# A change to a kernel

A Trainium2 kernel in raw Bass. Each change is traced through the code before it is run; then its result is given, and at the end why.

## The inputs

From the reference program:

~~~python
D_MODEL = 1024
BATCH = 1
SEQ = 256
DEPTH = 2
CHUNK = 64
Q_BLOCK = 128
D_FF = 2816
C_CONV = 512
CONV_WIDTH = 31
N_HEADS = 8
NOPE_DIM = 64
ROPE_DIM = 32
QK_DIM = NOPE_DIM + ROPE_DIM
V_DIM = 64
Q_LORA = 256
KV_LORA = 256
ROPE_THETA = 10000.0
EPS = 1e-6
D_IN = 2 * C_CONV + Q_LORA + KV_LORA + ROPE_DIM + 2 * D_MODEL
kernel_name = 'hybrid_conformer_mla_gated'
_drawn_inputs = setup_inputs
def setup_inputs(seed: int = 0) -> dict:
    key = jax.random.key(seed)
    ks = jax.random.split(key, 32)
    def nrm(k, shape, fan_in):
        return jax.random.normal(k, shape, jnp.float32) * fan_in ** -0.5
    def gain(k, shape):
        return 1.0 + 0.05 * jax.random.normal(k, shape, jnp.float32)
    def small(k, shape, s):
        return s * jax.random.normal(k, shape, jnp.float32)
    x = jax.random.normal(ks[0], (BATCH, SEQ, D_MODEL), jnp.float32)
    offset = jax.random.randint(ks[1], (BATCH, 1), 0, 1024, dtype=jnp.int32)
    positions = offset + jnp.arange(SEQ, dtype=jnp.int32)[None, :]
    return {
        'x': x,
        'positions': positions,
        'ffn1_norm': gain(ks[2], (DEPTH, D_MODEL)),
        'ffn1_w_gate': nrm(ks[3], (DEPTH, D_MODEL, D_FF), D_MODEL),
        'ffn1_w_up': nrm(ks[4], (DEPTH, D_MODEL, D_FF), D_MODEL),
        'ffn1_w_down': nrm(ks[5], (DEPTH, D_FF, D_MODEL), D_FF),
        'mix_norm': gain(ks[6], (DEPTH, D_MODEL)),
        'w_in': nrm(ks[7], (DEPTH, D_MODEL, D_IN), D_MODEL),
        'gate_bias': small(ks[8], (DEPTH, 2, D_MODEL), 0.1),
        'conv_w': nrm(ks[9], (DEPTH, CONV_WIDTH, C_CONV), CONV_WIDTH),
        'conv_b': small(ks[10], (DEPTH, C_CONV), 0.02),
        'conv_ln_g': gain(ks[11], (DEPTH, C_CONV)),
        'conv_ln_b': small(ks[12], (DEPTH, C_CONV), 0.02),
        'w_conv_out': nrm(ks[13], (DEPTH, C_CONV, D_MODEL), C_CONV),
        'cq_norm': gain(ks[14], (DEPTH, Q_LORA)),
        'ckv_norm': gain(ks[15], (DEPTH, KV_LORA)),
        'w_uq': nrm(ks[16], (DEPTH, Q_LORA, N_HEADS * QK_DIM), Q_LORA),
        'w_ukv': nrm(ks[17], (DEPTH, KV_LORA, N_HEADS * (NOPE_DIM + V_DIM)), KV_LORA),
        'q_norm': gain(ks[18], (DEPTH, QK_DIM)),
        'k_norm': gain(ks[19], (DEPTH, QK_DIM)),
        'w_mla_out': nrm(ks[20], (DEPTH, N_HEADS * V_DIM, D_MODEL), N_HEADS * V_DIM),
        'w_out': nrm(ks[21], (DEPTH, D_MODEL, D_MODEL), D_MODEL),
        'ffn2_norm': gain(ks[22], (DEPTH, D_MODEL)),
        'ffn2_w_gate': nrm(ks[23], (DEPTH, D_MODEL, D_FF), D_MODEL),
        'ffn2_w_up': nrm(ks[24], (DEPTH, D_MODEL, D_FF), D_MODEL),
        'ffn2_w_down': nrm(ks[25], (DEPTH, D_FF, D_MODEL), D_FF),
    }
def setup_inputs(seed=0):
    import zlib
    import numpy as np
    out = dict(_drawn_inputs(seed))
    spreads = {}
    factors = {'gate_bias': 3.198,
     'conv_b': 2.993,
     'conv_ln_b': 6.404,
     'cq_norm': 8.0,
     'ckv_norm': 7.192,
     'q_norm': 8.0,
     'k_norm': 8.0}
    for name, (base, spread) in spreads.items():
        noise = np.random.default_rng([zlib.crc32(name.encode()), seed]).standard_normal(out[name].shape)
        drawn = base * np.exp(spread * noise) if base else spread * noise
        out[name] = __import__('jax').numpy.asarray(drawn.astype(out[name].dtype))
    for name, factor in factors.items():
        out[name] = (out[name] * factor).astype(out[name].dtype)
    return out
~~~

## The kernel

This version passes the check below. Parts that the changes do not touch are left out, as marked.

~~~python
from contextlib import ExitStack
import numpy as np
import concourse.bass as bass
from concourse import mybir
ALU = mybir.AluOpType
ACT = mybir.ActivationFunctionType
AX = mybir.AxisListType
F32 = mybir.dt.float32
F32R = mybir.dt.float32r
BF16 = mybir.dt.bfloat16
I32 = mybir.dt.int32
U16 = mybir.dt.uint16
P = 128
DEPTH = 2
D = 1024
SEQ = 256
TT = SEQ // P
KD = D // P
F = 2816
FC = 256
# ... lines 21 to 24 left out
H = 8
NOPE, ROPE, VD = 64, 32, 64
QK = NOPE + ROPE
# ... lines 28 to 36 left out
UNIT = 4 * PR
RAW = 3
RING = 6
# ... lines 40 to 86 left out
V_LG = V_CB + CT
V_LB = V_LG + CT
V_CQ = V_LB + CT
V_CKV = V_CQ + 2
V_QK = V_CKV + 2
# ... lines 92 to 112 left out
def trunk(nc, a):
    with ExitStack() as ctx:
        def sb(name, shape, dt=F32):
            return ctx.enter_context(nc.sbuf_tensor(name, shape, dt))
        def sem(name):
            return ctx.enter_context(nc.semaphore(name))
        raw = sb("raw", [P, RAW, UNIT])
        whi = sb("whi", [P, RING, UNIT], F32R)
        wlo = sb("wlo", [P, RING, UNIT], F32R)
        x = sb("x", [P, TT, D])
        hThi = sb("hThi", [P, KD, SEQ], F32R)
        hTlo = sb("hTlo", [P, KD, SEQ], F32R)
# ... lines 125 to 141 left out
        fgain = sb("fgain", [P, 2, DEPTH, KD])
# ... lines 143 to 178 left out
        sgate = gates[:, 0, 0:TT * FC].rearrange("p (t f) -> p t f", t=TT)
# ... lines 180 to 188 left out
        bank = ctx.enter_context(nc.psum_tensor("bank", [P, 8, 512], F32))
        raw_landed = [sem(f"raw_landed{i}") for i in range(RAW)]
        whi_ready = sem("whi_ready")
        wlo_ready = sem("wlo_ready")
        unit_free = sem("unit_free")
        small_landed = sem("small_landed")
        x_landed = [sem(f"x_landed{t}") for t in range(TT)]
        x_first = sem("x_first")
        x_second = sem("x_second")
        gain_landed = sem("gain_landed")
        fgain_landed = [sem(f"fgain_landed{f}") for f in range(2)]
# ... lines 200 to 205 stand in the diff
        last_new = sem("last_new")
        bias_landed = sem("bias_landed")
        vec_landed = sem("vec_landed")
        vec_used = sem("vec_used")
        const_ready = sem("const_ready")
        dve_const = sem("dve_const")
# ... lines 212 to 218 left out
        ntr = sem("ntr")
        nhi = sem("nhi")
        nlo = sem("nlo")
# ... lines 222 to 302 left out
        wg = (a["ffn1_w_gate"], a["ffn2_w_gate"])
        wu = (a["ffn1_w_up"], a["ffn2_w_up"])
# ... lines 305 to 308 left out
        def unit_released(eng, l, u):
            eng.wait_ge(unit_free, l * U_LAYER + u + (RING + 1))
# ... lines 311 to 335 left out
        def per_turned(l, n, t, h):
            if (l, n) == (0, 0):
                return h * TT + t + 1
            return 2 * TT + 2 * (l * 3 + n - 1) + h + 1
        def norm_bank(l, n, t, h):
            return 6 + (t if (l, n) == (0, 0) else h)
# ... lines 342 to 348 left out
        def slot(u, n):
            return u % n
        def view(t, u0, n, k):
            return t[:, slot(u0, RING), 0:n].rearrange("p (k n) -> p k n", k=k)
# ... lines 353 to 358 left out
        def _(sp):
            def summed(l, u):
# ... lines 361 to 364 left out
                if name == "B22":
                    sp.wait_ge(sum_ready["T2"], per_block(l, f, c))
                    sp.wait_ge(sum_ready["T3"], per_block(l, f, c))
                elif name == "B21":
                    sp.wait_ge(sum_ready["T4"], per_block(l, f, c))
            def place(l, u, pairs):
                r = load_index(l, u)
                if r >= RAW:
                    before = loaded_unit(r - RAW)
                    sp.wait_ge(wlo_ready, before + 1)
                    summed(before // U_LAYER, before % U_LAYER)
                for dst, src in pairs:
                    sp.dma_start(dst, src).then_inc(raw_landed[r % RAW], 16)
            def gate_up(l, f, c, h):
                u = unit_gu(f, c, h)
                dst = raw[:, raw_slot(l, u), 0:2048].rearrange("p (k g n) -> p k g n", k=4, g=2)
                rows = slice(4 * h * P, 4 * (h + 1) * P)
                cols = slice(c * FC, (c + 1) * FC)
# ... lines 383 to 387 left out
            def chain_load(l, f, c, i):
                b = per_block(l, f, c) - 1
                if b % len(BLK) == 0:
                    if i == 0:
                        sp.wait_ge(sq_ready, per_norm(l, 2 * f, 1))
                    elif l or f:
                        sp.wait_ge(block_joined[1], nth_norm(l, 2 * f, 0) + 1)
                else:
                    last = unit_block(f, BLK[b % len(BLK) - 1], "T3" if i else "T4")
                    sp.wait_ge(wlo_ready, l * U_LAYER + last + 1)
                dst = chain[i].rearrange("p (k n) -> p k n", k=4)
                src = quarter_of((wg, wu)[i][f], l, c, 0)
                for k in (0, 2):
                    sp.dma_start(dst[:, k:k + 2, :], src[:, k:k + 2, :]).then_inc(chain_landed[i], 16)
            def lower_load(l, f, c, name):
                u = unit_block(f, c, name)
                dst = raw[:, raw_slot(l, u), 0:2048].rearrange("p (k n) -> p k n", k=4)
                src = quarter_of((wg if name == "B21" else wu)[f], l, c, 1)
                place(l, u, [(dst[:, k:k + 2, :], src[:, k:k + 2, :]) for k in (0, 2)])
            def down(l, f, c):
                u = unit_down(f, c)
                dst = raw[:, raw_slot(l, u), 0:2048].rearrange("p (k n) -> p k n", k=2)
                place(l, u, [
                    (dst[:, k, :], wd[f][l, c * FC + k * P:c * FC + (k + 1) * P, :]) for k in range(2)])
            def load_gain(l):
                unit_released(sp, l, unit_block(0, BLK[-1], "T4"))
                sp.dma_start(gain[:, :], norms[1][bass.ds(l, 1), :].to_broadcast([P, D])).then_inc(gain_landed, 16)
            def plane_turn(l, f, c):
                sp.wait_ge(planes_ready, per_turn(l, f, c) * TT)
                sp.wait_ge(joined, per_turn(l, f, c))
                sp.dma_start_transpose(turned[:, :, :], planes.rearrange("p b k t f -> p (b k t f)")
                                       ).then_inc(turned_landed, 16)
            def block_turn(g, h):
                sp.wait_ge(block_planes[h], g + 1)
                sp.dma_start_transpose(block_turned[h][:, :, :], block_words[h].bitcast(U16)).then_inc(block_landed[h], 16)
            def norm_turn(l, n, t):
                for h in range(2):
                    block_turn(nth_norm(l, n, t), h)
# ... lines 426 to 431 stand in the diff
                rows = slice((4 * h + 2 * q) * P, (4 * h + 2 * q + 2) * P)
                if u >= RAW:
                    sp.wait_ge(wlo_ready, u - RAW + 1)
                for g, w in enumerate((wg[0], wu[0])):
                    sp.dma_start(dst[:, 2 * q:2 * q + 2, g, :],
                                 w[0, rows, c * FC:(c + 1) * FC].rearrange("(k p) n -> p k n", p=P)).then_inc(landed, 16)
            def ffn(l, f):
                def first():
                    if l == 0 and f == 0:
# ... lines 441 to 447 stand in the diff
                            first_quarter(u, 0, first_landed[u])
                            first_quarter(u, 1, raw_landed[slot(u, RAW)])
                        for t in range(TT):
                            sp.dma_start(posi[:, t:t + 1], a["positions"][0, t * P:(t + 1) * P].unsqueeze(1)
                                         ).then_inc(small_landed, 16)
                    else:
                        gate_up(l, f, 0, 0)
# ... lines 455 to 460 left out
                first()
# ... lines 462 to 507 left out
            def block_of(l, u, w, r0, k, c0, n):
                dst = raw[:, raw_slot(l, u), 0:k * n].rearrange("p (k n) -> p k n", k=k)
# ... lines 510 to 513 left out
            for l in range(DEPTH):
# ... lines 515 to 518 left out
                sp.wait_ge(vec_used, l + 1)
                sp.dma_start(vec[:, :], a["vec"][l]).then_inc(vec_landed, 16)
                for n, w in enumerate((a["q_norm"], a["k_norm"])):
                    sp.dma_start(qkg[:, n, :], w[bass.ds(l, 1), NOPE:QK].to_broadcast([P, ROPE])).then_inc(vec_landed, 16)
# ... lines 523 to 541 left out
            sp.wait_ge(x_new, 6 * DEPTH + 1)
            sp.dma_start(a["out"][0, 0:P, :], x[:, 0, :]).then_inc(stored, 16)
            for h in range(2):
                sp.wait_ge(last_new, h + 1)
                sp.dma_start(a["out"][0, P:SEQ, h * 512:(h + 1) * 512], x[:, 1, h * 512:(h + 1) * 512]).then_inc(stored, 16)
            sp.wait_ge(gain_landed, 16 * DEPTH)
            sp.wait_ge(stored, 16 * 3)
        @block.gpsimd
        def _(pool):
# ... lines 551 to 603 left out
            for l in range(DEPTH):
# ... lines 605 to 650 left out
                def split(u):
                    n = USED[u]
                    pool.wait_ge(whi_ready, l * U_LAYER + u + 1)
                    nc.gpsimd.tensor_tensor(wlo[:, slot(u, RING), 0:n], raw[:, raw_slot(l, u), 0:n],
                                            whi[:, slot(u, RING), 0:n].bitcast(F32),
                                            ALU.subtract).then_inc(wlo_ready, 1)
# ... lines 657 to 664 left out
        def _(pe):
# ... lines 666 to 670 left out
            def keep_busy(n):
                for _ in range(n):
                    nc.tensor.matmul(bank[:, 3, :], zero[:, 0:P], zero[:, :], start=True, stop=True)
# ... lines 674 to 684 left out
            def norm(l, n, t):
# ... lines 686 to 689 left out
                for h in range(2):
                    if t:
                        pe.wait_ge(nlo, per_norm_half(l, n, 0, h))
# ... lines 693 to 696 left out
                    ins.then_inc(ntr, 1)
            def ffn(l, f):
                n = 2 * f
                def gate_up(c, t, between=None):
# ... lines 701 to 709 left out
                    for h in range(2):
                        if c == 0:
                            pe.wait_ge(nlo, per_norm_half(l, n, t, h))
# ... lines 713 to 718 left out
                        if t == 1:
                            ins.then_inc(unit_free, 1)
# ... lines 721 to 724 left out
                def block_product(c, name, b, lhs, start=True, stop=True):
# ... lines 726 to 730 left out
                    ins.then_inc(unit_free, 1)
                def mixed_T(h, t):
                    def of(k):
                        cols = slice(t * P, (t + 1) * P)
# ... lines 735 to 762 left out
                    block_product(c, "T3", 4, mixed_T(0, 1), start=False)
                    pe.wait_ge(gu_ready, per_gu(l, f, at6, 1))
                    block_product(c, "T4", 7, plain_T(1, 1))
                    down(c - 1, 0)
                    down(c - 1, 1)
                def first_turn(t, h):
                    pe.wait_ge((x_first, x_second)[t] if h == 0 else x_landed[t], 16)
                    if h:
                        pe.wait_ge(nlo, per_norm_half(0, 0, t, 0))
                    for k in range(4):
                        ins = nc.tensor.transpose(bank[:, norm_bank(0, 0, t, h), k * P:(k + 1) * P],
                                                  x[:, t, (4 * h + k) * P:(4 * h + k + 1) * P], ident[:, :])
                    ins.then_inc(ntr, 1)
                def first_products(t, h, q, between=None):
                    def term(left, right, first=False, last=False):
                        for k in (2 * q, 2 * q + 1):
                            ins = nc.tensor.matmul(bank[:, 4 + t, :], left[:, 4 * h + k, t * P:(t + 1) * P],
                                                   view(right, h, 2048, 4)[:, k, :],
                                                   start=first and (h, k) == (0, 0), stop=last and (h, k) == (1, 3))
                        return ins
                    pe.wait_ge(nhi, per_norm_half(0, 0, t, h))
                    if q == 0:
                        pe.wait_ge(first_hi, h + 1)
                    else:
                        pe.wait_ge(whi_ready, h + 1)
                    term(hThi, whi, first=True)
                    if t == 0:
                        pe.wait_ge(nlo, per_norm_half(0, 0, t, h))
                        term(hTlo, whi)
                    if between:
                        between()
                    if q == 0:
                        pe.wait_ge(first_lo, h + 1)
                    else:
                        unit_waits(pe, 0, h)
                    ins = term(hThi, wlo, last=t == 0)
                    if t == 1:
# ... lines 800 to 810 stand in the diff
                                first_turn(1, 1)
                                turn_factors(1)
                            elif (h, q) == (1, 1):
                                ins.then_inc(gu_done, 1)
                            ins = first_products(1, h, q)
                        ins.then_inc(unit_free, 1)
                def second_gate_up(t):
                    for h in range(2):
                        for k in range(4):
                            if t == 0 and k == 0:
                                pe.wait_ge(first_lo, 3 + h)
                            elif t == 0 and k == 2:
                                unit_waits(pe, 0, 2 + h)
                            ins = products(gu_bank(1, t), hT(4 * h + k, t), wt(2 + h, 2048, 4, k, slice(0, 2 * FC)),
                                           start=(h == 0 and k == 0), stop=(h == 1 and k == 3))
                        if t == 1:
                            ins.then_inc(unit_free, 1)
# ... lines 828 to 835 left out
                def down(c, t, last=False, between=None):
# ... lines 837 to 842 left out
                    for k, m in order:
                        if between and (k, m) == (1, 0):
                            between()
                        ins = products(bank[:, 2 * t + m, :], gT((c % 2) * 2 + k, t),
                                       wt(unit_down(f, c), 2048, 2, k, slice(m * 512, (m + 1) * 512)),
                                       start=(c == 0 and k == 0),
                                       stop=last and k == 1, skip=True)
                        if final and (k, m) == (1, 0):
                            ins.then_inc(last_half, 1)
                    if t == 1:
                        ins.then_inc(unit_free, 1)
                    elif last:
                        ins.then_inc(acc_done, 1)
# ... lines 856 to 862 stand in the diff
                        pe.wait_ge(fgain_ready, 2)
                    else:
                        gate_up(0, 0, between=lambda: norm(l, n, 1))
                        gate_up(0, 1)
                        for t in range(TT):
                            gate_up(1, t)
                def pair(c):
# ... lines 870 to 881 left out
                first()
# ... lines 883 to 898 left out
            def conv_in(l, j, base, b0, between=None):
                for g in range(2):
# ... lines 901 to 909 left out
                    ins.then_inc(unit_free, 1)
# ... lines 911 to 947 left out
            def rows_out(l, u, units, lhs, t, b0, done, between={}):
                for i in range(units):
# ... lines 950 to 958 left out
                    if t == 1:
                        ins.then_inc(unit_free, 1)
# ... lines 961 to 977 left out
            def mixer(l):
# ... lines 979 to 996 left out
                for t in range(TT):
# ... lines 998 to 1005 left out
                    ins.then_inc(unit_free if t else q_done, 1)
                for t in range(TT):
# ... lines 1008 to 1016 left out
                    ins.then_inc(unit_free if t else kv_done, 1)
                pe.wait_ge(q_ready, (l + 1) * 4)
                conv_in(l, 1, M_C23, 0)
                for u8 in range(8):
# ... lines 1021 to 1027 left out
                    for t in range(TT):
# ... lines 1029 to 1042 left out
                        if t == 1:
                            ins.then_inc(unit_free, 1)
# ... lines 1045 to 1060 left out
                for t in range(TT):
                    pe.wait_ge(gate_sum, l * 8 + (6 if t == 0 else 8))
                    rows_out(l, UM + M_MLA, 2, gT, t, 2 - 2 * t, mla_done,
                             between={0: lambda: out_half(0), 1: lambda: out_half(1)} if t == 0 else
# ... lines 1065 to 1075 left out
                rows_out(l, UM + M_CO, 2, hT, 0, 4, co_done,
                         between={0: lambda: conv_half(0), 1: lambda: conv_half(1)})
# ... lines 1078 to 1082 left out
                rows_out(l, UM + M_WO, 4, hT, 1, 2, acc_done,
                         between={0: lambda: second_tile(0), 2: lambda: second_tile(1)})
            pe.sem_inc(unit_free, RING)
            pe.wait_ge(dve_const, 1)
            keep_busy(4)
            pe.wait_ge(const_ready, 4)
            turn_factors(0)
            keep_busy(1)
# ... lines 1091 to 1095 left out
        def _(act):
            def rounded(l, u, src):
                act.wait_ge(unit_free, l * U_LAYER + u + 1)
                nc.scalar.activation(whi[:, slot(u, RING), 0:USED[u]], src, ACT.Copy).then_inc(whi_ready, 1)
            def split(l, u):
                raw_waits(act, l, u)
                rounded(l, u, raw[:, raw_slot(l, u), 0:USED[u]])
# ... lines 1103 to 1108 left out
                                     accum_out=ss[:, t:t + 1]).then_inc(sq_ready, 1)
            def first_split(u, q):
                if q == 0:
                    act.wait_ge(first_landed[u], 32)
                else:
                    raw_waits(act, 0, u)
                act.wait_ge(unit_free, u + 1)
# ... lines 1116 to 1121 stand in the diff
                for k in range(4 * h, 4 * h + 4):
                    ins = nc.scalar.activation(hThi[:, k, t * P:(t + 1) * P],
                                               bank[:, norm_bank(l, n, t, h), (k - 4 * h) * P:(k - 4 * h + 1) * P],
                                               ACT.Copy,
                                               scale=fgain[:, n // 2, l, k:k + 1])
                ins.then_inc(nhi, 1)
            def load_factors(f):
                act.dma_start(gain_rows[f], norms[2 * f].rearrange("l (k p) -> (l k) p", p=P)).then_inc(fgain_landed[f], 16)
            def factors(f):
                act.wait_ge(fgain_turned, f + 1)
                nc.scalar.activation(fgain[:, f, :, :].rearrange("p l k -> p (l k)"), bank[:, f, 0:DEPTH * KD],
                                     ACT.Copy).then_inc(fgain_ready, 1)
            def ffn_rounds(l, n, t):
                for h in range(2):
                    gained_round(l, n, t, h)
            def block_split(g, h, words):
                nc.scalar.activation(block_words[h].bitcast(U16).rearrange("p (b k f) -> p b k f", b=2, k=4),
                                     words.bitcast(U16).rearrange("p (k f b) -> p b k f", k=4, b=2),
                                     ACT.Copy).then_inc(block_planes[h], 1)
            def block_round(g, h, t, ready):
                act.wait_ge(block_joined[h], g + 1)
                nc.scalar.activation(hThi[:, 4 * h:4 * h + 4, t * P:(t + 1) * P],
                                     block_out[h].rearrange("p (k n) -> p k n", k=4), ACT.Copy).then_inc(ready, 1)
# ... lines 1145 to 1148 left out
            def block_gained(l, n, t):
                for h in range(2):
                    act.wait_ge(block_joined[h], nth_norm(l, n, t) + 1)
                    for k in range(4):
                        ins = nc.scalar.activation(hThi[:, 4 * h + k, t * P:(t + 1) * P],
                                                   block_out[h][:, k * P:(k + 1) * P], ACT.Copy,
                                                   scale=fgain[:, n // 2, l, 4 * h + k:4 * h + k + 1])
                    ins.then_inc(nhi, 1)
            def norm_round(l, n, t):
                for h in range(2):
                    act.wait_ge(ntr, per_turned(l, n, t, h))
                    nc.scalar.activation(hThi[:, 4 * h:4 * h + 4, t * P:(t + 1) * P],
                                         bank[:, 6 + h, :].rearrange("p (k n) -> p k n", k=4),
                                         ACT.Copy).then_inc(nhi, 1)
            def ffn(l, f):
                def silu(c, t):
# ... lines 1165 to 1172 left out
                    nc.scalar.activation(sgate[:, t, :], gu_bank(c, t)[:, 0:FC], ACT.Silu,
                                         scale=rs[:, t:t + 1]).then_inc(silu_ready, 1)
                def keep(c, i, name):
# ... lines 1176 to 1185 left out
                    nc.scalar.activation(kept[(0, 2, 1, 3)[i]], bank[:, 5 if i == 1 else 4, :],
                                         ACT.Copy).then_inc(kept_ready, 1)
                def block_silu(c, t):
                    act.wait_ge((c11_ready, c21_ready)[t], per_block(l, f, c))
                    o = kept[3 * t]
                    nc.scalar.activation(o, o, ACT.Silu, scale=rs[:, t:t + 1]).then_inc(silu_ready, 2)
# ... lines 1192 to 1203 left out
                def mixed_round():
                    act.wait_ge(mix_step, (l * 2 + f + 1) * 5)
                    nc.scalar.activation(sThi[:, :, :], mixed, ACT.Copy).then_inc(mixed_hi, 1)
                def split_planes(c, t):
# ... lines 1208 to 1211 left out
                    nc.scalar.activation(planes[:, :, :, t, :], words, ACT.Copy).then_inc(planes_ready, 1)
                def round_joined(c):
# ... lines 1214 to 1216 left out
                    nc.scalar.activation(gThi[:, (c % 2) * 2:(c % 2) * 2 + 2, :], g_turned.rearrange("p (k n) -> p k n", k=2),
                                         ACT.Copy).then_inc(ghi, 2)
                def round_gu(c, t):
                    act.wait_ge(gtr, (l * 2 + f) * TT + t + 1)
                    nc.scalar.activation(gThi[:, (c % 2) * 2:(c % 2) * 2 + 2, t * P:(t + 1) * P],
                                         bank[:, 6 - 2 * t, 0:2 * P].rearrange("p (k n) -> p k n", k=2),
                                         ACT.Copy).then_inc(ghi, 1)
                def first():
# ... lines 1225 to 1351 left out
            def mixer(l):
# ... lines 1353 to 1378 left out
                for j in range(2):
                    act.wait_ge(lat_tr, l * 2 + j + 1)
                    for k in range(2):
                        nc.scalar.activation(gThi[:, 2 * j + k, :], bank[:, 6 + j, k * SEQ:(k + 1) * SEQ], ACT.Copy,
                                             scale=vec[:, V_CQ + 2 * j + k:V_CQ + 2 * j + k + 1]).then_inc(lat_hi, 1)
                one()
                unit_released(act, l, UM + M_C01 + 1)
                nc.scalar.activation(cacc[:, 0:2, :].rearrange("p c n -> p (c n)"), bank[:, 5, :], ACT.Tanh,
                                     scale=0.5).then_inc(tanh_ready, 1)
                one()
                for t in range(TT):
                    for b, c0, c1 in q_pieces(t):
# ... lines 1391 to 1394 left out
                        nc.scalar.activation(qtok[:, t, :, :].rearrange("p h d -> p (h d)")[:, c0:c1], b,
                                             ACT.Copy).then_inc(q_ready, 1)
# ... lines 1397 to 1399 left out
                for t in range(TT):
# ... lines 1401 to 1404 left out
                    for m in range(2):
                        kv = bank[:, 3 + 2 * t + m, :].rearrange("p (h d) -> p h d", h=4)
                        nc.scalar.activation(ktok[:, t, 4 * m:4 * m + 4, 0:NOPE], kv[:, :, 0:NOPE],
                                             ACT.Copy).then_inc(kv_ready, 1)
                        nc.scalar.activation(vtok[:, t, 4 * m:4 * m + 4, :], kv[:, :, NOPE:NOPE + VD],
                                             ACT.Copy).then_inc(kv_ready, 1)
                    act.wait_ge(pool_step, l * N_ROT + 7)
                    nc.scalar.activation(ktok[:, t, 1:H, NOPE:QK],
                                         ktok[:, t, 0:1, NOPE:QK].to_broadcast([P, H - 1, ROPE]),
                                         ACT.Copy).then_inc(kr_ready, 1)
# ... lines 1415 to 1426 left out
                nc.scalar.activation(cacc[:, 2:4, :].rearrange("p c n -> p (c n)"), bank[:, 1, :], ACT.Tanh,
                                     scale=0.5).then_inc(tanh_ready, 1)
                def head_copy(h):
                    act.wait_ge(qkt_done, l * H + h + 1)
                    for j in range(2):
                        nc.scalar.activation(qkT[0:QK, h % 2, j * SEQ:(j + 1) * SEQ],
                                             bank[0:QK, 4, j * SEQ:(j + 1) * SEQ], ACT.Copy,
                                             scale=vec[0:QK, V_QK + j:V_QK + j + 1]).then_inc(qkt_ready, 1)
# ... lines 1435 to 1440 left out
                def head_probs(h):
                    act.wait_ge(pt_done, l * H + h + 1)
                    nc.scalar.activation(pT[:, h % 2, :], bank[:, 4, 0:3 * P], ACT.Copy).then_inc(pt_ready, 1)
                def head_scale(h):
                    act.wait_ge(rsum_ready, l * H + h + 1)
                    nc.scalar.activation(prob[:, 0, 0:P], prob[:, 0, 0:P], ACT.Copy, scale=rsum[h % 2][:, 0:1])
                    nc.scalar.activation(prob[:, 1, :], prob[:, 1, :], ACT.Copy,
                                         scale=rsum[h % 2][:, 1:2]).then_inc(prob_ready, 1)
                def head_hi(h):
                    act.wait_ge(pv_done, l * H + h + 1)
                    rows = slice(h % 2 * VD, (h % 2 + 1) * VD)
                    nc.scalar.activation(gThi[rows, h // 2, :], bank[rows, 6, 0:SEQ], ACT.Copy).then_inc(ot_hi, 1)
                def gate_tanh(g):
                    for t in range(TT):
                        act.wait_ge(gate_sum, l * 8 + (g * 2 + t + 1))
                        o = gates[:, t, g * C:(g + 1) * C]
                        nc.scalar.activation(o, o, ACT.Tanh, scale=0.5).then_inc(gate_ready, 1)
# ... lines 1458 to 1486 left out
                for h in range(2):
                    for ct in (2 * h, 2 * h + 1):
                        nc.scalar.activation(cacc[:, ct, :], bank[:, 6 + h, (ct % 2) * SEQ:(ct % 2 + 1) * SEQ], ACT.Silu,
                                             scale=vec[:, V_LG + ct:V_LG + ct + 1],
                                             bias=vec[:, V_LB + ct:V_LB + ct + 1]).then_inc(act_silu, 1)
                    act.wait_ge(act_silu, l * CT + 2 * h + 2)
                    nc.scalar.activation(hThi[:, 2 * h:2 * h + 2, :], cacc[:, 2 * h:2 * h + 2, :],
                                         ACT.Copy).then_inc(c_hi, 1)
                one()
                one()
                for h in range(2):
                    act.wait_ge(yt_done, l * 2 + h + 1)
                    nc.scalar.activation(hThi[:, 4 * h:4 * h + 4, 0:P],
                                         bank[:, h, :].rearrange("p (k n) -> p k n", k=4), ACT.Copy).then_inc(yt_hi, 1)
# ... lines 1501 to 1507 left out
                assert next(s) == UB[1] + 2
            load_factors(0)
            act.wait_ge(const_ready, 2)
            nc.scalar.activation(small[:, 89:90], expo[:, :], ACT.Silu)
            load_factors(1)
            factors(0)
# ... lines 1514 to 1521 stand in the diff
                    block_gained(l, 0, 0)
                    ffn_rounds(l, 0, 1)
                ffn(l, 0)
                for h in range(2):
                    block_round(nth("mix", l), h, 0, nhi)
                norm_squares(l, 1, 1)
# ... lines 1528 to 1537 left out
        def _(dve):
            def remainder(l, u, src):
                dve.wait_ge(whi_ready, l * U_LAYER + u + 1)
                n = USED[u]
                nc.vector.tensor_tensor(wlo[:, slot(u, RING), 0:n], src, whi[:, slot(u, RING), 0:n].bitcast(F32),
                                        ALU.subtract).then_inc(wlo_ready, 1)
            def split(l, u):
                remainder(l, u, raw[:, raw_slot(l, u), 0:USED[u]])
            def rest(out, in_, hi):
                return nc.vector.tensor_tensor(out, in_, hi.bitcast(F32), ALU.subtract)
# ... lines 1548 to 1551 left out
            def block_rest(h, t):
                return rest(hTlo[:, 4 * h:4 * h + 4, t * P:(t + 1) * P], block_out[h].rearrange("p (k n) -> p k n", k=4),
# ... lines 1554 to 1558 left out
            def block_gained_rest(l, n, t):
                for h in range(2):
                    dve.wait_ge(nhi, per_norm_half(l, n, t, h))
                    for k in range(4):
                        o = hTlo[:, 4 * h + k, t * P:(t + 1) * P]
                        ins = nc.vector.scalar_tensor_tensor(out=o, in0=block_out[h][:, k * P:(k + 1) * P],
                                                             scalar=fgain[:, n // 2, l, 4 * h + k:4 * h + k + 1],
                                                             in1=hThi[:, 4 * h + k, t * P:(t + 1) * P].bitcast(F32),
                                                             op0=ALU.mult, op1=ALU.subtract)
                    ins.then_inc(nlo, 1)
            def norm_scale(l, n, t):
                dve.wait_ge(sq_ready, per_norm(l, n, t))
                nc.vector.tensor_scalar(ms[:, t:t + 1], ss[:, t:t + 1], 1.0 / D, EPS, ALU.mult,
                                        ALU.add).then_inc(ms_ready, 1)
            def norm_apply(l, n, t):
# ... lines 1574 to 1576 left out
                nc.vector.scalar_tensor_tensor(out=htok[:, t * D:(t + 1) * D], in0=x[:, t, :],
                                               scalar=rs[:, t:t + 1], in1=gain[:, :], op0=ALU.mult,
                                               op1=ALU.mult).then_inc(h_ready, 1)
            def norm_rest(l, n, t):
                for h in range(2):
                    dve.wait_ge(nhi, per_norm_half(l, n, t, h))
                    rest(hTlo[:, 4 * h:4 * h + 4, t * P:(t + 1) * P],
                         bank[:, 6 + h, :].rearrange("p (k n) -> p k n", k=4),
                         hThi[:, 4 * h:4 * h + 4, t * P:(t + 1) * P]).then_inc(nlo, 1)
            def first_split(u, q):
                if q == 0:
                    dve.wait_ge(first_hi, u + 1)
                else:
                    dve.wait_ge(whi_ready, u + 1)
                cols = slice(q * 1024, (q + 1) * 1024)
                nc.vector.tensor_tensor(wlo[:, slot(u, RING), cols], raw[:, slot(u, RAW), cols],
                                        whi[:, slot(u, RING), cols].bitcast(F32),
                                        ALU.subtract).then_inc(wlo_ready if q else first_lo, 1)
            def first_squares():
                dve.wait_ge(x_first, 16)
# ... lines 1597 to 1602 stand in the diff
                for k in range(4 * h, 4 * h + 4):
                    ins = nc.vector.scalar_tensor_tensor(out=hTlo[:, k, t * P:(t + 1) * P],
                                                         in0=bank[:, norm_bank(l, n, t, h),
                                                                  (k - 4 * h) * P:(k - 4 * h + 1) * P],
                                                         scalar=fgain[:, n // 2, l, k:k + 1],
                                                         in1=hThi[:, k, t * P:(t + 1) * P].bitcast(F32),
                                                         op0=ALU.mult, op1=ALU.subtract)
                ins.then_inc(nlo, 1)
            def residual(l, stage, t, b0, u_last):
# ... lines 1612 to 1615 left out
                nc.vector.scalar_tensor_tensor(out=x[:, t, :], in0=bank[:, b0:b0 + 2, :].rearrange("p b n -> p (b n)"),
                                               scalar=0.5, in1=x[:, t, :], op0=ALU.mult,
                                               op1=ALU.add).then_inc(x_new, 1)
            def ffn(l, f):
                def mul(c, t):
# ... lines 1621 to 1627 left out
                    nc.vector.scalar_tensor_tensor(out=gu[:, t, :], in0=gu_bank(c, t)[:, FC:2 * FC],
                                                   scalar=rs[:, t:t + 1], in1=sgate[:, t, :], op0=ALU.mult,
                                                   op1=ALU.mult).then_inc(gu_ready, 1)
# ... lines 1631 to 1679 left out
                def whole_rows():
                    dve.wait_ge(nhi, per_norm_half(l, 2 * f, 1, 1))
                    dve.wait_ge(nlo, per_norm_half(l, 2 * f, 1, 1))
# ... lines 1683 to 1699 left out
                def up_first(c):
                    unit_released(dve, l, unit_block(f, c, "B22"))
                    dve.wait_ge(kept_ready, (per_block(l, f, c) - 1) * 4 + 3)
                    nc.vector.tensor_tensor(kept[1], bank[:, 5, :], kept[1], ALU.subtract).then_inc(c12_ready, 1)
                def up_second(c):
                    dve.wait_ge(kept_ready, per_block(l, f, c) * 4)
                    nc.vector.tensor_tensor(kept[2], kept[2], kept[3], ALU.subtract).then_inc(c22_ready, 1)
# ... lines 1707 to 1710 left out
                def block_mul(c, t):
                    dve.wait_ge(silu_ready, per_gu(l, f, c, t))
                    dve.wait_ge((c12_ready, c22_ready)[t], per_block(l, f, c))
                    nc.vector.scalar_tensor_tensor(out=kept[1 + t], in0=kept[1 + t], scalar=rs[:, t:t + 1],
                                                   in1=kept[3 * t], op0=ALU.mult, op1=ALU.mult).then_inc(gu_ready, 2)
# ... lines 1716 to 1836 left out
            def mixer(l):
# ... lines 1838 to 1869 left out
                ready = []
# ... lines 1871 to 1922 left out
                def head_max(h):
# ... lines 1924 to 1929 left out
                    nc.vector.tensor_tensor_reduce(out=prob[:, 0, 0:P], in0=bank[:, 5, 0:P], in1=mask[:, P:2 * P],
                                                   scale=neg_qscale[:, h:h + 1], scalar=3e38, op0=ALU.add,
                                                   op1=ALU.min, accum_out=neg_max[:, 0:1]).then_inc(max_ready, 1)
                    nc.vector.tensor_tensor_reduce(out=prob[:, 1, :], in0=bank[:, 5, P:3 * P], in1=mask[:, :],
                                                   scale=neg_qscale[:, H + h:H + h + 1], scalar=3e38, op0=ALU.add,
# ... lines 1935 to 1980 left out
                def gated(t, half, b0, ready_sem):
                    o = gates[:, t, half * D:(half + 1) * D]
                    nc.vector.scalar_tensor_tensor(out=o, in0=o, scalar=1.0,
                                                   in1=bank[:, b0:b0 + 2, :].rearrange("p b n -> p (b n)"),
                                                   op0=ALU.add, op1=ALU.mult).then_inc(ready_sem, 1)
                dve.wait_ge(lnr_ready, l + 1)
                for t in range(TT):
                    nc.vector.tensor_scalar(ctok[:, t, :, :], bank[:, 7 - 2 * t, :].rearrange("p (a n) -> p a n", a=2),
                                            moments[:, t, 0:1], rs[:, t:t + 1], ALU.subtract,
                                            ALU.mult).then_inc(ln_ready, 1)
# ... lines 1991 to 1993 left out
                for h in range(2):
                    dve.wait_ge(c_hi, l * 2 + h + 1)
                    rest(hTlo[:, 2 * h:2 * h + 2, :], cacc[:, 2 * h:2 * h + 2, :],
                         hThi[:, 2 * h:2 * h + 2, :]).then_inc(c_lo, 1)
# ... lines 1998 to 2001 left out
                for t in range(TT):
# ... lines 2003 to 2013 left out
                    if t == 0:
                        unit_waits(dve, l, POOL_LATE)
                        one()
                        for h in range(2):
                            dve.wait_ge(yt_hi, l * 4 + h + 1)
                            rest(hTlo[:, 4 * h:4 * h + 4, 0:P], bank[:, h, :].rearrange("p (k n) -> p k n", k=4),
                                 hThi[:, 4 * h:4 * h + 4, 0:P]).then_inc(yt_lo, 1)
# ... lines 2021 to 2034 left out
            dve.sem_inc(joined, 1)
            dve.sem_inc(vec_used, 1)
            dve.sem_inc(x_new, TT)
            for l in range(DEPTH):
                def rest_of(n, t):
                    for h in range(2):
# ... lines 2041 to 2048 stand in the diff
                    norm_scale(0, 0, 0)
                else:
                    block_gained_rest(l, 0, 0)
                    residual(l - 1, 2, 1, 2, UB[1] + U_FFN - 1)
                    norm_scale(l, 0, 0)
                    rest_of(0, 1)
                ffn(l, 0)
                for h in range(2):
                    block_join(nth("mix", l), h)
                    dve.wait_ge(nhi, per_norm_half(l, 1, 0, h))
                    block_rest(h, 0).then_inc(nlo, 1)
# ... lines 2060 to 2072 left out
            for h in range(2):
# ... lines 2074 to 2078 left out
                nc.vector.scalar_tensor_tensor(out=o, in0=bank[:, 2 + h, :], scalar=0.5, in1=o, op0=ALU.mult,
# ... lines 2080 to 2103 left out
~~~

## The check

Each version is built for the chip and then run in the instruction-level simulator with its race detector on. The run must end, and the outputs must be finite and agree with the reference within bounds. A version can fail by a data race, a semaphore race, a deadlock, NaN or inf, wrong values, a read of memory that it has not written, or a refusal by the build. The simulator fills memory that was never written with NaN and refuses most reads of bytes that still belong to an earlier tile.

## Change 1, to the kernel above

~~~diff
--- before.py
+++ after.py
@@ -200,6 +200,11 @@
         fgain_turned = sem("fgain_turned")
         fgain_ready = sem("fgain_ready")
         first_landed = [sem(f"first_landed{u}") for u in range(4)]
+        first_piece = sem("first_piece")
+        pair_hi = sem("pair_hi")
+        pair_lo = sem("pair_lo")
+        piece_hi = sem("piece_hi")
+        piece_lo = sem("piece_lo")
         first_hi = sem("first_hi")
         first_lo = sem("first_lo")
         last_half = sem("last_half")
@@ -426,6 +431,12 @@
             def x_half(t, h, landed):
                 sp.dma_start(x[:, t, h * 512:(h + 1) * 512],
                              a["x"][0, t * P:(t + 1) * P, h * 512:(h + 1) * 512]).then_inc(landed, 16)
+            def first_pieces():
+                dst = raw[:, slot(0, RAW), 0:2048].rearrange("p (k g n) -> p k g n", k=4, g=2)
+                for k in range(2):
+                    for g, w in enumerate((wg[0], wu[0])):
+                        sp.dma_start(dst[:, k, g, :], w[0, k * P:(k + 1) * P, 0:FC]
+                                     ).then_inc((first_piece, first_landed[0])[k], 16)
             def first_quarter(u, q, landed):
                 c, h = u // 2, u % 2
                 dst = raw[:, slot(u, RAW), 0:2048].rearrange("p (k g n) -> p k g n", k=4, g=2)
@@ -441,7 +452,10 @@
                         for h in range(2):
                             if h:
                                 x_half(0, 1, x_landed[0])
-                            first_quarter(h, 0, first_landed[h])
+                            if h == 0:
+                                first_pieces()
+                            else:
+                                first_quarter(h, 0, first_landed[h])
                             x_half(1, h, x_landed[1] if h else x_second)
                             first_quarter(h, 1, raw_landed[slot(h, RAW)])
                         for u in (2, 3):
@@ -800,11 +814,28 @@
                         pe.wait_ge(nlo, per_norm_half(0, 0, t, h))
                         ins = term(hTlo, whi, last=True)
                     return ins
+                def opening_products():
+                    def product(left, right, k, first=False):
+                        nc.tensor.matmul(bank[:, 4, :], left[:, k, 0:P], view(right, 0, 2048, 4)[:, k, :],
+                                         start=first, stop=False)
+                    pe.wait_ge(pair_hi, 1)
+                    pe.wait_ge(piece_hi, 1)
+                    product(hThi, whi, 0, first=True)
+                    pe.wait_ge(pair_lo, 1)
+                    product(hTlo, whi, 0)
+                    pe.wait_ge(piece_lo, 1)
+                    product(hThi, wlo, 0)
+                    pe.wait_ge(first_hi, 1)
+                    product(hThi, whi, 1)
+                    product(hTlo, whi, 1)
+                    first_turn(1, 0)
+                    pe.wait_ge(first_lo, 1)
+                    product(hThi, wlo, 1)
                 def first_gate_up():
                     for h in range(2):
                         for q in range(2):
                             first_quarter = (h, q) == (0, 0)
-                            ins = first_products(0, h, q, between=(lambda: first_turn(1, 0)) if first_quarter else None)
+                            ins = opening_products() if first_quarter else first_products(0, h, q)
                             if first_quarter:
                                 first_turn(0, 1)
                             elif (h, q) == (0, 1):
@@ -856,7 +887,7 @@
                 def first():
                     if l == 0 and f == 0:
                         first_turn(0, 0)
-                        keep_busy(10)
+                        keep_busy(4)
                         first_gate_up()
                         for t in range(TT):
                             second_gate_up(t)
@@ -1116,6 +1147,19 @@
                 cols = slice(q * 1024, (q + 1) * 1024)
                 nc.scalar.activation(whi[:, slot(u, RING), cols], raw[:, slot(u, RAW), cols],
                                      ACT.Copy).then_inc(whi_ready if q else first_hi, 1)
+            def opening_split(k):
+                act.wait_ge((first_piece, first_landed[0])[k], 32)
+                act.wait_ge(unit_free, 1)
+                cols = slice(k * 512, (k + 1) * 512)
+                nc.scalar.activation(whi[:, slot(0, RING), cols], raw[:, slot(0, RAW), cols],
+                                     ACT.Copy).then_inc((piece_hi, first_hi)[k], 1)
+            def opening_round(i, ready):
+                act.wait_ge(ntr, per_turned(0, 0, 0, 0))
+                act.wait_ge(fgain_ready, 1)
+                for k in (2 * i, 2 * i + 1):
+                    ins = nc.scalar.activation(hThi[:, k, 0:P], bank[:, norm_bank(0, 0, 0, 0), k * P:(k + 1) * P],
+                                               ACT.Copy, scale=fgain[:, 0, 0, k:k + 1])
+                ins.then_inc(ready, 1)
             def gained_round(l, n, t, h):
                 act.wait_ge(ntr, per_turned(l, n, t, h))
                 act.wait_ge(fgain_ready, n // 2 + 1)
@@ -1514,8 +1558,14 @@
             for l in range(DEPTH):
                 if l == 0:
                     for h in range(2):
-                        gained_round(0, 0, 0, h)
-                        first_split(h, 0)
+                        if h == 0:
+                            opening_round(0, pair_hi)
+                            opening_split(0)
+                            opening_split(1)
+                            opening_round(1, nhi)
+                        else:
+                            gained_round(0, 0, 0, h)
+                            first_split(h, 0)
                         gained_round(0, 0, 1, h)
                         first_split(h, 1)
                 else:
@@ -1597,6 +1647,22 @@
                 dve.wait_ge(x_landed[0], 16)
                 nc.vector.tensor_tensor_reduce(out=htok[:, 0:D], in0=x[:, 0, :], in1=x[:, 0, :], scale=1.0, scalar=0.0,
                                                op0=ALU.mult, op1=ALU.add, accum_out=ss[:, 0:1]).then_inc(sq_ready, 1)
+            def opening_split(k):
+                dve.wait_ge((piece_hi, first_hi)[k], 1)
+                cols = slice(k * 512, (k + 1) * 512)
+                nc.vector.tensor_tensor(wlo[:, slot(0, RING), cols], raw[:, slot(0, RAW), cols],
+                                        whi[:, slot(0, RING), cols].bitcast(F32),
+                                        ALU.subtract).then_inc((piece_lo, first_lo)[k], 1)
+            def opening_rest(i, high, ready):
+                dve.wait_ge(high, 1)
+                dve.wait_ge(fgain_ready, 1)
+                for k in (2 * i, 2 * i + 1):
+                    ins = nc.vector.scalar_tensor_tensor(out=hTlo[:, k, 0:P],
+                                                         in0=bank[:, norm_bank(0, 0, 0, 0), k * P:(k + 1) * P],
+                                                         scalar=fgain[:, 0, 0, k:k + 1],
+                                                         in1=hThi[:, k, 0:P].bitcast(F32),
+                                                         op0=ALU.mult, op1=ALU.subtract)
+                ins.then_inc(ready, 1)
             def gained_rest(l, n, t, h):
                 dve.wait_ge(nhi, per_norm_half(l, n, t, h))
                 dve.wait_ge(fgain_ready, n // 2 + 1)
@@ -2041,8 +2107,14 @@
                         gained_rest(l, n, t, h)
                 if l == 0:
                     for h in range(2):
-                        gained_rest(0, 0, 0, h)
-                        first_split(h, 0)
+                        if h == 0:
+                            opening_rest(0, pair_hi, pair_lo)
+                            opening_split(0)
+                            opening_split(1)
+                            opening_rest(1, nhi, nlo)
+                        else:
+                            gained_rest(0, 0, 0, h)
+                            first_split(h, 0)
                         gained_rest(0, 0, 1, h)
                         first_split(h, 1)
                     first_squares()
~~~

### Trace

1. The hunks, in order.
   - Five semaphores are added: `first_piece`, `pair_hi`, `pair_lo`, `piece_hi`, `piece_lo`.
   - SP gains `first_pieces`: four loads into `raw` slot 0, columns 0:1024.
   - SP calls it in place of `first_quarter(0, 0, first_landed[0])`.
   - PE gains `opening_products` on bank 4, with `first_turn(1, 0)` inside, and `first_gate_up` calls it for (h, q) = (0, 0).
   - `keep_busy(10)` becomes `keep_busy(4)`.
   - ACT gains `opening_split` (`whi` slot 0) and `opening_round` (bank 6 to `hThi`), called for h = 0.
   - DVE gains `opening_split` (`wlo` slot 0) and `opening_rest` (bank 6 to `hTlo`), called for h = 0.

2. Loads. `dst` is `raw` viewed as k=4, g=2, so n = 2048/8 = 256 = FC. Piece k, g covers columns k*512 + g*256 onward: k=0 fills 0:512 and k=1 fills 512:1024. Source `w[0, k*P:(k+1)*P, 0:FC]` is [128, 256], matching `dst[:, k, g, :]`. The old quarter with q=0, h=0, c=0 loaded rows 0:256 into the same 1024 columns. Each k has two DMAs of 16, so `first_piece` ends at 32 and `first_landed[0]` ends at 32. `wait_ge((first_piece, first_landed[0])[k], 32)` needs every increment of both DMAs. The Trainium skill's DMA page says only the full count means the data landed, and that holds here. Units 1 to 3 keep their own `first_landed[u]`.

3. ACT splits. `opening_split(0)` rounds columns 0:512 and signals `piece_hi`; `opening_split(1)` rounds 512:1024 and signals `first_hi`. Together they are the old 0:1024 of `first_split(0, 0)`. `first_hi` is still raised once for unit 0, then for unit 1 by `first_split(1, 0)`, so `first_hi >= h + 1` keeps its meaning. `unit_free >= 1` is met by `pe.sem_inc(unit_free, RING)`, which adds 6 before any product. Columns 1024:2048 still come from `first_split(0, 1)`.

4. DVE splits. For k=0 it waits `piece_hi` 1, then subtracts 0:512 and raises `piece_lo`; for k=1 it waits `first_hi` 1, then 512:1024 and raises `first_lo`. Raw bytes are reached through ACT's own wait on the DMA. Counts of `first_lo` remain one per unit, so `first_lo >= 3 + h` for units 2 and 3 is undisturbed.

5. Activations of h = 0. `opening_round(0)` writes `hThi` k=0,1 and raises `pair_hi`; `opening_round(1)` writes k=2,3 and raises `nhi` to 1. The next `nhi` increments come from `gained_round` (0,0,1,0), then (0,0,0,1), then (0,0,1,1), the former order. DVE writes `hTlo` k=0,1 after `pair_hi` and raises `pair_lo`; it writes k=2,3 after `nhi` and raises `nlo` to 1. The first user of k=2,3 on PE is `first_products(0, 0, 1)`, which waits `nhi`, `whi_ready` and `nlo`. All four blocks are covered.

6. PE products on bank 4.
   - k=0: hi×hi after `pair_hi` and `piece_hi`, with start=True; lo×hi after `pair_lo`; hi×lo after `piece_lo`.
   - k=1: hi×hi and lo×hi after `first_hi`; hi×lo after `first_lo`.
   - `view(right, 0, 2048, 4)[:, k, :]` is columns k*512:(k+1)*512, matching the pieces.

   The old path made the same six products, with start only on the first. Does a second start clear bits in the bank? `first_turn(1, 0)` writes bank 7, `first_turn(0, 1)` bank 6 and `keep_busy` bank 3, so bank 4 is cleared once. The sum differs only in order.

7. Return value. `opening_products` returns None. For (0, 0) the branch runs `first_turn(0, 1)` and then `ins = first_products(1, h, q)` rebinds `ins`; only after q = 1 does `ins.then_inc(unit_free, 1)` use it. None is never dereferenced. `first_products(1, 0, 0)` reads `whi` and `wlo` columns 0:1024; PE has already waited on both pieces, and it waits `first_hi` and `first_lo` again.

8. Is there a cycle? PE turn (0,0) gives `ntr` 1. ACT runs round 0, split 0, split 1, round 1, needing only `ntr` 1, `fgain_ready` 1, `unit_free` 1 and DMAs. DVE follows ACT. PE's waits on `pair_*`, `piece_*` and `first_*` are met by these. `first_turn(1, 0)` brings `ntr` to 2 after `first_hi`, and ACT's next `gained_round(0, 0, 1, 0)` needs `per_turned` = 2. `first_turn(0, 1)` waits `nlo` 1, which DVE reaches without further PE work; it makes `ntr` 3 = 1*2+0+1. No cycle appears.

9. Reuse of bank 6. `first_turn(0, 1)` overwrites bank 6 after `nlo` 1. That increment sits on the last of DVE's four bank reads; DVE's last pair waited `nhi`, which follows ACT's last bank read. The write is therefore behind every reader.

10. Do ACT and DVE meet in bank 6? Formerly ACT finished all four reads before `nhi` released DVE. Now DVE's `opening_rest(0)` reads columns 0:256 after `pair_hi`, while ACT's `opening_round(1)` reads 256:512 with no wait on `pair_lo`. No semaphore orders these two reads. The Trainium skill's PSUM page counts read against read in one bank and quadrant as a collision on silicon. No bytes are written, so there is no conflict over data.

    In time, ACT has two 512-column activations between its pairs, by the ScalarE page's 186 ns + 0.833·N about 600 ns each. DVE's two 128-column operations start at once after `pair_hi`; at about 120+128 cycles they end near 520 ns. DVE has no earlier work queued in this opening loop, so an actual overlap is unlikely. A check that demands ordering of reads in one bank would still object.

11. Remaining places. Fewer `keep_busy` matmuls remove no wait. `opening_rest` has one PSUM input, one SBUF tensor and an SBUF scalar, legal for VectorE; fp32 scalar and operands match `gained_rest`. The total of semaphores cannot be formed with lines left out, but growth is five.

12. Weighing. Counts, columns, start flags and reuse all close. The riskiest new access is ACT's second pair of reads of bank 6 beside DVE's first pair. It touches no written byte, and the two splits on ACT keep the pairs apart in time, with `nlo` guarding the next write. The forecast is a pass, with an unordered bank read as the remaining risk.

Verdict before the run: it passes the check (chance of passing: 66 in 100).

### Result

The version failed with a data race.

~~~text
PsumBankConflict: PSUM bank conflict (core 0): DVE READ(bank) and the earlier Activation READ(bank) both use PSUM bank 6, partitions 0-31, and nothing orders them: the earlier instruction is Activation instruction #10 and engine DVE is only synchronized with Activation instructions through #6.
Prior Instruction I-6591 : ACT Activation out=[dt.float32r@hThi_set+768:[[2048, 128], [1, 128]]] in=[dt.float32@bank_set+3456:[[4096, 128], [1, 128]], 0, dt.float32@fgain_set+3:[[32, 128], [1, 1]], 0] func=ActivationFunctionType.Copy  update:S[nhi]++1
Current Instruction I-8390 : DVE TensorScalarPtr wait:S[fgain_ready]>=1 out=[dt.float32r@hTlo_set:[[2048, 128], [1, 128]]] in=[dt.float32@bank_set+3072:[[4096, 128], [1, 128]], dt.float32@fgain_set:[[32, 128], [1, 1]], dt.float32@hThi_set:[[2048, 128], [1, 128]]] op0=AluOpType.mult reverse0=False op1=AluOpType.subtract reverse1=False apply_transpose=False is_tensor_scalar_addr=False is_scalar_tensor_tensor=True is_tensor_tensor_scan=False negate_second_output=False 
~~~

## Trying a fix

Step 10 found this: bank 6 is read by `opening_rest(0, pair_hi, pair_lo)` (I-8390, offset 3072) and `opening_round(1, nhi)` (I-6591, offset 3456, Activation #10) unordered, as `pair_hi` covers only #6. Making ACT wait for `pair_lo` orders every such pair and keeps the early first pair.

~~~diff
--- before.py
+++ after.py
@@ -1563,4 +1563,5 @@
                             opening_split(0)
                             opening_split(1)
+                            act.wait_ge(pair_lo, 1)
                             opening_round(1, nhi)
                         else:
~~~

Both DVE reads of `opening_rest(0, pair_hi, pair_lo)` now precede ACT's second pair, and `nhi` still orders that pair before DVE's second. DVE reaches `pair_lo` from `pair_hi` and `fgain_ready`, both raised earlier by ACT, so no cycle arises. Semaphore counts and space stay unchanged, and `first_turn(0, 1)` still waits on `nlo`. The remaining risk is a later fault hidden by this one, likely small. Chance of passing: 90 in 100.

The patched version passed the check.

The run confirms that `act.wait_ge(pair_lo, 1)` orders the bank 6 reads and that the added wait makes no deadlock; the patched version was not run on a chip. Part of DVE's work before `opening_rest` is left out, so the code shown does not settle by itself that DVE reaches it without waiting for a later ACT step; for that the text rests on the run. The patch cures the fault. It gives up the freedom of ACT's second pair to run beside DVE's first, while the early first pair and the split pieces of the change stay.

## Why change 1 failed

The deciding rule stands in the message and in the Trainium skill's PSUM page: two engines in one bank and quadrant must be ordered, reads included. Before the change, `gained_round` raised `nhi` after its last read of the bank and `gained_rest` waited for it, so all four ACT reads came before DVE's first.

On a chip, overlapping reads raise `PSUM_COLLISION` and mostly return wrong data. Two splits separate ACT's own two pairs, and whether its second pair ever overlaps DVE's first is not run.

The trace in hindsight. Step 10 found the exact pair and the missing wait on `pair_lo`. It then set the finding aside with "No bytes are written, so there is no conflict over data" and a time estimate. By the PSUM page that it cites, colliding reads mostly return wrong data although no byte is written, so that sentence is false, and duration orders nothing. "DVE has no earlier work queued in this opening loop" says nothing of the work before the loop, and part of that prologue is left out. A late DVE would move its reads towards ACT's second pair.

Step 12 kept the risk in words but ranked it below a pass, although step 10 had already said that a check of bank order would object. Its clause "the two splits on ACT keep the pairs apart in time" takes the same estimate for an order.

To carry over. When a semaphore on the first part of one engine's accesses to a PSUM bank releases a second engine into that bank, check that the first engine's remaining accesses to the same bank and 32-partition quadrant are ordered against it, reads against reads included. An estimate of durations does not supply that order.
